# A change to a kernel

A Trainium2 kernel in raw Bass. Each change is traced through the code before it is run; then its result is given, and at the end why.

## The inputs

From the reference program:

~~~python
D_MODEL = 1024
BATCH = 1
SEQ = 512
DEPTH = 2
GRID_W = 64
CTX_LEN = 256
N_EVEN = (DEPTH + 1) // 2
N_ODD = DEPTH // 2
RNN_WIDTH = D_MODEL // 2
LRU_HEADS = 8
LRU_HEAD_DIM = RNN_WIDTH // LRU_HEADS
LRU_CONV = 4
LRU_C = 8.0
LRU_A_MIN = 0.9
LRU_A_MAX = 0.999
HYENA_WIDTH = D_MODEL // 2
HYENA_ORDER = 2
HYENA_SHORT_CONV = 3
FILTER_EMB = 33
FILTER_HIDDEN = 64
HYENA_DECAY_TARGET = 1e-2
HYENA_FAST_PCT = 0.3
HYENA_SLOW_PCT = 1.5
HYENA_SHIFT = 0.05
IN_WIDTH = 2 * RNN_WIDTH + (HYENA_ORDER + 1) * HYENA_WIDTH
CONF_KERNEL = 31
N_EXPERTS = 16
EC_CAPACITY = 2
EXPERT_FF = 1024
N_MOD = 6
EPS = 1e-6
DEPTH_2 = 1
N_MIXERS = 4
MIX_WIDTH = 256
HEAD_DIM = 64
N_HEADS = 4
NORM_EPS = 1e-6
NEG_INF = -1e30
GDN_CONV = 4
GDN_CHUNK = 64
SG_CHUNK = 128
SG_GROUPS = 4
SG_GROUP_DIM = MIX_WIDTH // SG_GROUPS
RWKV_DECAY_RANK = 64
RWKV_A_RANK = 64
RWKV_GN_EPS = 64e-5
RW_WIDTH = 3 * MIX_WIDTH + RWKV_DECAY_RANK + RWKV_A_RANK
NSA_KV_DIM = HEAD_DIM
NSA_CMP_LEN = 32
NSA_SEL_BLOCK = 64
def setup_inputs(seed=0):
    out = dict(first_inputs(seed))
    for name, value in second_inputs(seed + 1).items():
        if name != "x":
            out[name + "_2"] = value
    return out
def setup_inputs(seed=0):
    import zlib
    import numpy as np
    out = dict(_drawn_inputs(seed))
    spreads = {}
    factors = {'conv_a_b': 2.772,
     'lru_br': 51.932,
     'lru_bi': 27.395,
     'conv_b_b': 6.671,
     'filt_freq': 2.904,
     'cf_b1': 8.0,
     'cf_dw_b': 7.293,
     'cf_ln_b': 8.0,
     'cf_b2': 8.0,
     'sg_ln_gain_2': 4.685,
     'sg_ln_bias_2': 32.819,
     'sg_b_s_2': 3.004,
     'rw_w_up_2': 3.293,
     'rw_a0_2': 5.545,
     'rw_k_k_2': 136.26,
     'rw_k_a_2': 3.283,
     'rw_gn_bias_2': 8.0,
     'nsa_cmp_pos_2': 4.99,
     'gdn_norm_2': 2.736,
     'rw_gn_gain_2': 2.978}
    for name, (base, spread) in spreads.items():
        noise = np.random.default_rng([zlib.crc32(name.encode()), seed]).standard_normal(out[name].shape)
        drawn = base * np.exp(spread * noise) if base else spread * noise
        out[name] = jnp.asarray(drawn.astype(out[name].dtype))
    for name, factor in factors.items():
        out[name] = (out[name] * factor).astype(out[name].dtype)
    return out
~~~

## The kernel

This version passes the check below. Parts that the changes do not touch are left out, as marked.

~~~python
import itertools
import math
import numpy as np
import concourse.bass as bass
from concourse import mybir
F32 = mybir.dt.float32
ALU = mybir.AluOpType
ACT = mybir.ActivationFunctionType
AXX = mybir.AxisListType.X
P = 128
T = 512
D = 1024
# ... lines 13 to 26 left out
GRID_W = 64
# ... lines 28 to 31 left out
NCMP = T // 16 - 1
# ... lines 33 to 39 left out
QKV, GZ, SU, SV, SZ, RK, RZ, NQ, NKV, NZ, NPROJ = 0, 6, 8, 10, 12, 14, 21, 23, 25, 28, 30
# ... lines 41 to 108 left out
    rows = [p % 32 == 8 * i + 4 * (np.arange(P)[None, :] // 64) for i in range(4)]
# ... lines 110 to 136 left out
class Kernel:
# ... lines 138 to 157 left out
        self.bank = [nc.alloc_psum_tensor(f"bank{i}", [P, 512], F32) for i in range(8)]
# ... lines 159 to 164 left out
    def up(self, sem, name=None, step=1):
        s = self.sem(sem)
        self.count[sem] += step
        if name is not None:
            assert name not in self.counted, name
            self.counted[name] = (sem, self.count[sem])
        return s, step
    def at(self, name):
        sem, value = self.known[name] if self.known else ("vector", 1)
        return self.sem(sem), value
    def vec(self, ins, name=None):
        ins.then_inc(*self.up("vector", name))
        self.nc.vector.wait_ge(self.sems["vector"], self.count["vector"])
    def act(self, ins, name=None):
        ins.then_inc(*self.up("scalar", name))
        self.nc.scalar.wait_ge(self.sems["scalar"], self.count["scalar"])
    def mm(self, out, lhsT, rhs, start=True, stop=True):
        return self.nc.tensor.matmul(out, lhsT, rhs, start=start, stop=stop, skip_group_check=True)
    def turn(self, out, in_, n=P):
        return self.nc.tensor.transpose(out, in_, self.con("ident", 0, n, 0, n))
# ... lines 185 to 195 left out
    def blocks(self, name, i):
# ... lines 197 to 230 left out
def strips_tensor(k, name, c, kd, src, b):
# ... lines 232 to 234 left out
        ins = k.mm(k.bank[b][32 * g:32 * g + 32, 0:P], k.con("ones", 0, 32), src[:, g * P:(g + 1) * P], c == 0, c == kd - 1)
    ins.then_inc(*k.up("tensor", f"{name}.sum{c}"))
# ... lines 237 to 241 left out
def strips_vector(k, name, kd, b, i=0, eps=EPS):
    v, r = k.nc.vector, k.RT[:, i, :]
    v.wait_ge(*k.at(f"{name}.sum{kd - 1}"))
# ... lines 245 to 249 left out
    rows = k.RT[:, i, :] if rows is None else rows
# ... lines 251 to 264 left out
        k.vec(v.scalar_tensor_tensor(out=dst(c), in0=src(c), scalar=k.GA[:, slot, c:c + 1], in1=k.bank[b][:, :],
                                     op0=ALU.mult, op1=ALU.mult), f"{name}.scaled{c}")
# ... lines 267 to 273 left out
    for _ in stream:
# ... lines 275 to 285 left out
def project_steps(k, name, sources, free=(None, None)):
    p = k.nc.sync
    for i, src in enumerate(sources):
        last = f"{name}.mm{i - 2}" if i >= 2 else free[i]
        if last:
            p.wait_ge(*k.at(last))
# ... lines 292 to 381 left out
def pair_vector(k, f, name, i, gate, last, between=None):
# ... lines 383 to 414 left out
def dwconv_vector(k, dst, src, n, wname, w0, stride, ntap, lead, bname=None, b0=0, name=None):
    v, last = k.nc.vector, [j for j in range(ntap) if j != lead][-1]
# ... lines 417 to 421 left out
    for j in range(ntap):
        d = j - lead
        if d:
            lo, hi = max(0, -d), min(n, n - d)
# ... lines 426 to 441 left out
        k.vec(v.scalar_tensor_tensor(out=tmp3, in0=tmp3, scalar=1.0 / d, in1=tmp2, op0=ALU.add, op1=ALU.mult))
    k.vec(v.scalar_tensor_tensor(out=tmp, in0=tmp3, scalar=1.0, in1=tmp, op0=ALU.add, op1=ALU.mult))
    k.vec(v.tensor_scalar(x, x, 0.0, None, ALU.max))
    k.vec(v.scalar_tensor_tensor(out=x, in0=tmp, scalar=2.0, in1=x, op0=ALU.mult, op1=ALU.add), f"{name}.softplus")
# ... lines 446 to 452 left out
def adaln_sync(k, wm, lo, hi, free=()):
    p, slots = k.nc.sync, wm.shape[1]
    for n in range(lo, hi):
# ... lines 456 to 458 left out
        elif n - lo < len(free):
            p.wait_ge(*k.at(free[n - lo]))
        src = k.a["w_mod"][layer].rearrange("(k p) c -> k p c", p=P)[j % KD][:, (j // KD) * 2048:(j // KD + 1) * 2048]
        p.dma_start(wm[:, (n - lo) % slots, :], src).then_inc(*k.up(f"wm{lo}_{(n - lo) % slots}", f"ad.w{n}", 16))
# ... lines 463 to 479 left out
def turned_tensor(k, g, rows):
# ... lines 481 to 483 left out
        ins = k.turn(k.bank[4 + g % 2][:, j * P:(j + 1) * P], rows[:, j * P:(j + 1) * P])
    ins.then_inc(*k.up("tensor", f"ad.turned{g}"))
# ... lines 486 to 499 left out
def mods_vector(k, g):
    v, layer, i = k.nc.vector, g // 3, g % 3
    v.wait_ge(*k.at(f"ad.turned{g}"))
    turned = k.bank[4 + g % 2][:, :].rearrange("p (j q r) -> p q j r", q=4, r=32)
# ... lines 504 to 508 left out
    for _ in range(n):
# ... lines 510 to 514 left out
        self.both = at.sb("filt_both", [P, RW])
# ... lines 516 to 526 left out
        at = Place(k.nc, k.base)
# ... lines 528 to 575 left out
    for _ in range(count):
# ... lines 577 to 598 left out
    for c, _ in enumerate(rms_tensor(k, "rx", KD, T, 6)):
# ... lines 600 to 602 left out
    for j, _ in enumerate(bins_tensor(k, f, 0)):
# ... lines 604 to 607 left out
    for _ in taps_tensor(k, f, 1):
# ... lines 609 to 611 left out
    for _ in range(count):
        k.mm(k.bank[b][:, 0:NFIRST - 1], k.con("ones"), k.C[:, 0:NFIRST - 1])
def taps_tensor(k, f, o):
    t, bank = k.nc.tensor, k.bank
    for n in range(2):
# ... lines 617 to 623 left out
        cols = slice(n * P, (n + 1) * P)
# ... lines 625 to 631 left out
def bins_tensor(k, f, o):
    t, bank = k.nc.tensor, k.bank
    t.wait_ge(*k.at(f"sp.parts{o}.1"))
    for j in range(9):
# ... lines 636 to 638 left out
        if j < 8:
            part = f.parts[:, (0, 1, 2, 3)[j // 2], :, :]
# ... lines 641 to 657 left out
    k.vec(v.scalar_tensor_tensor(out=dst, in0=q, scalar=-c1, in1=dst, op0=ALU.mult, op1=ALU.add))
    k.vec(v.scalar_tensor_tensor(out=dst, in0=q, scalar=-(2 * math.pi - c1), in1=dst, op0=ALU.mult, op1=ALU.add))
    k.vec(v.tensor_scalar(dst, dst, 3.1415925, -3.1415925, ALU.min, ALU.max), name)
def opening_vector(k, m, f):
    v, bank, SPL = k.nc.vector, k.bank, k.SPL
# ... lines 663 to 699 left out
def mean_vector(k, name, kd, n, r, b):
    v = k.nc.vector
    v.wait_ge(*k.at(f"{name}.sum{kd - 1}"))
# ... lines 703 to 711 left out
    v, bank, q, parts = k.nc.vector, k.bank, f.q, f.parts
# ... lines 713 to 730 left out
    k.vec(k.nc.vector.scalar_tensor_tensor(out=dst, in0=src, scalar=k.GA[:, slot, c:c + 1], in1=r, op0=ALU.mult, op1=ALU.mult),
          f"{name}.scaled{c}")
def opening_scalar(k, m, f):
# ... lines 734 to 751 left out
    s.wait_ge(*k.at(f"rc.sum{KD - 1}"))
# ... lines 753 to 765 left out
def squares_scalar(k, name, src, chunks, n):
    s = k.nc.scalar
    for c in chunks:
        if c >= 2:
            s.wait_ge(*k.at(f"{name}.sum{c - 2}"))
# ... lines 771 to 783 left out
def block_sync(k, n):
    if n >= 2:
        k.nc.sync.wait_ge(*k.at(f"in{n - 2}.mm"))
    k.nc.sync.dma_start(k.W[:, n % 2, :, :], k.blocks("w_in", BLOCKS[n])).then_inc(*k.up(f"w{n % 2}", f"in{n}.w", 16))
def block_tensor(k, n, b, last=None):
    t = k.nc.tensor
    t.wait_ge(*k.at(f"in{n}.w"))
    if last:
        t.wait_ge(*k.at(last))
    for c in range(KD):
        ins = k.mm(k.bank[b][:, :], k.W[:, n % 2, c, :], k.H[:, c, :], c == 0, c == KD - 1)
# ... lines 795 to 801 left out
        ins = k.mm(k.bank[6][:, 0:TC], k.W[:, n % 2, c, :], m.xc[:, c, :], c == 0, c == KD - 1)
# ... lines 803 to 808 left out
def other_sync(k, m, u):
    p = k.nc.sync
    c, n, x, _, _ = unit_of(m, u)
# ... lines 812 to 816 left out
def unit_tensor(k, m, u):
    t, bank = k.nc.tensor, k.bank
    c, n, x, _, _ = unit_of(m, u)
# ... lines 820 to 831 left out
    s, bank = k.nc.scalar, k.bank
# ... lines 833 to 851 left out
    k.vec(v.scalar_tensor_tensor(out=s, in0=a, scalar=1.0, in1=s, op0=ALU.add, op1=ALU.mult))
    k.vec(v.scalar_tensor_tensor(out=h, in0=a, scalar=1.0, in1=h, op0=ALU.add, op1=ALU.mult))
# ... lines 854 to 870 left out
def hyena_turn_tensor(k, m, o):
    t, bank = k.nc.tensor, k.bank
# ... lines 873 to 882 left out
    ins.then_inc(*k.up("tensor", f"hy{o}.turned"))
def hyena_turn_scalar(k, m, o):
    k.nc.scalar.wait_ge(*k.at(f"hy{o}.turned"))
# ... lines 886 to 889 left out
    t, bank = k.nc.tensor, k.bank
# ... lines 891 to 901 left out
    v, bank, kf, sd = k.nc.vector, k.bank, m.kf, m.sd
# ... lines 903 to 915 left out
    t, bank = k.nc.tensor, k.bank
# ... lines 917 to 929 left out
    k.vec(v.scalar_tensor_tensor(out=front, in0=front, scalar=bias, in1=b[:, 0:TC], op0=ALU.mult, op1=ALU.add))
    k.vec(v.scalar_tensor_tensor(out=back, in0=back, scalar=bias, in1=b[:, 0:TC], op0=ALU.mult, op1=ALU.add))
# ... lines 932 to 936 left out
def out_sync(k, m, experts):
    p = k.nc.sync
    for i in range(KD):
# ... lines 940 to 954 left out
        p.dma_start(out_weights(k, m, i % 3), k.blocks("w_out", i)).then_inc(*k.up(f"wo{i % 3}", f"wo.w{i}", 16))
def out_half_tensor(k, m, i, q):
    for c in range(4 * q, 4 * q + 4):
        ins = k.mm(k.bank[4 + i % 4][:, :], out_weights(k, m, i % 3)[:, c, :], m.pr[:, 4 + c, :], c == 0, c == KD - 1)
# ... lines 959 to 984 left out
        k.vec(v.scalar_tensor_tensor(out=k.X[:, i, :], in0=k.bank[4 + i % 4][:, :], scalar=k.MOD[:, 0, 16 + i, 0:1],
                                     in1=k.X[:, i, :], op0=ALU.mult, op1=ALU.add), f"wo.out{i}")
# ... lines 987 to 992 left out
    rows = adaln_sync(k, m.filters.wm, KD, 2 * KD, [f"ad.row{n}" for n in (6, 7, 5)])
    for _ in range(3):
# ... lines 995 to 1004 left out
    rows = adaln_sync(k, m.wm, 2 * KD, NEARLY)
# ... lines 1006 to 1013 left out
        for _ in range(ROWS_WITH.get(n, 0)):
# ... lines 1015 to 1027 left out
    rows = adaln_tensor(k, m.wm, k.cs, 2 * KD, NEARLY, k.mrow)
# ... lines 1029 to 1061 left out
    rows = adaln_vector(k, 2 * KD, NEARLY)
# ... lines 1063 to 1125 left out
        L, at = f"_{layer}", Place(k.nc, k.base)
# ... lines 1127 to 1135 left out
        self.late, self.both = work[0:NE, 576:576 + CAP], work[0:NE, 640:640 + CAP]
# ... lines 1137 to 1141 left out
        self.pt, self.tok = k.R, k.mrow
# ... lines 1143 to 1162 left out
        up = [(i, q, e, j) for i in range(NPAIR) for e in range(2) for j in range(2) for q in (1, 3)]
# ... lines 1164 to 1185 left out
def experts_sync(k, m, early):
    p, last = k.nc.sync, len(m.order)
# ... lines 1188 to 1220 left out
def route_sums_tensor(k, m, c, squares):
# ... lines 1222 to 1230 left out
        ins = k.mm(b[:, P:P + NE], k.con("ones"), m.sh[:, :], False, True)
    ins.then_inc(*k.up("tensor", f"{m.name}.n.sum{c}"))
def route_tensor(k, m):
    t, bank, name = k.nc.tensor, k.bank, m.name
    t.wait_ge(*k.at(f"{name}.raw"))
    k.turn(bank[1][:, 0:P], m.raw[:, 0:P]).then_inc(*k.up("tensor", f"{name}.columns"))
# ... lines 1237 to 1241 left out
        ins = k.turn(bank[2][0:3 * NE, n * P:(n + 1) * P], flat[:, n * NE:(n + 3) * NE])
# ... lines 1243 to 1247 left out
    k.turn(bank[3][:, 0:NE], m.bars, NE).then_inc(*k.up("tensor", f"{name}.bars"))
# ... lines 1249 to 1266 left out
    s, bank, name = k.nc.scalar, k.bank, m.name
# ... lines 1268 to 1278 left out
def route_vector(k, m):
    v, bank, name, SM = k.nc.vector, k.bank, m.name, k.SM
    v.wait_ge(*k.at(f"{name}.n.sum{KD - 1}"))
# ... lines 1282 to 1334 left out
        ins = k.mm(b[:, 0:NE + 1], picked(m, i)[:, n, :, :].rearrange("p e c -> p (e c)"), m.told[:, n, :], n == 0, n == NT - 1)
# ... lines 1336 to 1344 left out
def give_vector(k, m, i):
    g = m.gate[:, i % 2, :]
    k.vec(k.nc.vector.tensor_scalar(m.pt[:, :], m.tok[:, :], g[:, 0:1], g[:, 1:2], ALU.is_equal, ALU.mult), f"{m.name}.pt{i}")
# ... lines 1348 to 1363 left out
def gather_tensor(k, m, i, h):
# ... lines 1365 to 1377 left out
    for c in range(4 * h, 4 * h + 4):
        dst = b[:, (c % 4) * P:(c % 4 + 1) * P]
        if fetched(i):
            ins = k.turn(dst, rows_of(m, i)[:, c * P:(c + 1) * P])
# ... lines 1382 to 1422 left out
def hidden_tensor(k, m, i, e):
    t, bank = k.nc.tensor, k.bank
    t.wait_ge(*k.at(f"{m.name}.hs{i}.{e}"))
    for c in range(4):
        ins = k.turn(bank[2 + e][:, c * P:(c + 1) * P], m.hs[:, e, c * P:(c + 1) * P])
    ins.then_inc(*k.up("tensor", f"{m.name}.hidden{i}.{e}"))
def hidden_scalar(k, m, i, e):
    k.nc.scalar.wait_ge(*k.at(f"{m.name}.hidden{i}.{e}"))
    k.act(k.nc.scalar.copy(m.hst[:, e, :, :], fm3(k.bank[2 + e][:, :], 4)), f"{m.name}.hst{i}.{e}")
def scatter_bank(k, i, c):
    return k.bank[4 + c % (4 if i == NPAIR - 1 else 2)]
def scatter_tensor(k, m, i, chunks=range(KD)):
    t, back = k.nc.tensor, 4 if i == NPAIR - 1 else 2
    t.wait_ge(*k.at(f"{m.name}.pt{i}"))
    for c in chunks:
# ... lines 1438 to 1440 left out
        k.mm(scatter_bank(k, i, c)[:, :], m.yy[:, c * P:(c + 1) * P], m.pt[:, :]).then_inc(
# ... lines 1442 to 1446 left out
        k.vec(v.scalar_tensor_tensor(out=k.X[:, c, :], in0=scatter_bank(k, i, c)[:, :], scalar=k.MOD[:, m.layer, 40 + c, 0:1],
                                     in1=k.X[:, c, :], op0=ALU.mult, op1=ALU.add), f"{m.name}.add{i}.{c}")
# ... lines 1449 to 1468 left out
def down_scalar(k, m, i, f):
    k.nc.scalar.wait_ge(*k.at(f"{m.name}.down{i}.{f}.1"))
    k.act(k.nc.scalar.copy(m.yy[:, 512 * f:512 * f + 512], k.bank[f][:, :]))
    for c in range(4 * f, 4 * f + 4):
        k.here_as(f"{m.name}.yy{i}.{c}", "scalar")
def down_part_scalar(k, m, i, f, g):
    o = 512 * f + 256 * g
    k.nc.scalar.wait_ge(*k.at(f"{m.name}.down{i}.{f}.1.{g}"))
    k.act(k.nc.scalar.copy(m.yy[:, o:o + 256], k.bank[1 + g][:, 0:256]))
# ... lines 1478 to 1480 left out
    t, bank = k.nc.tensor, k.bank
# ... lines 1482 to 1575 left out
        at = Place(k.nc, k.base)
        self.wm = at.sb("cf_wmod", [P, 8, 2048])
        low, at = at.then(), Place(k.nc, k.base + 14 * 8192)
# ... lines 1579 to 1585 left out
        self.rows = at.sb("cf_rows", [P, 512])
SEVEN = (1, 2, 3, 5, 6, 7)
EXPAND_BANKS = ((6, 7), (0, 1))
def expand_sync(k, m):
    for i in range(KD):
        if i >= 2:
            k.nc.sync.wait_ge(*k.at(f"c1.d{i - 2}"))
        for e in range(2):
            k.nc.sync.dma_start(m.fast.w[i % 2][:, e, :, :], k.blocks("cf_w1", i + KD * (1 - e))).then_inc(
# ... lines 1595 to 1633 left out
def expand_scalar(k, m):
    s, f, gs = k.nc.scalar, m.fast, m.gs
    for i in range(KD):
# ... lines 1637 to 1639 left out
        if i in SEVEN:
            k.act(s.copy(f.u[:, 1:3, :].rearrange("p e t -> p (e t)"), a[:, :]), f"c1.p{i}")
            s.wait_ge(*k.at(f"c1.b{i}"))
            k.act(s.copy(m.q[:, :], b[:, :]), f"c1.q{i}")
# ... lines 1644 to 1652 left out
def expand_vector(k, m):
    v, f, u, gs = k.nc.vector, m.fast, m.u, m.gs
    rows, half = T // GRID_W, (CF_K - 1) // 2
# ... lines 1656 to 1659 left out
    for i in range(KD):
# ... lines 1661 to 1675 left out
        k.vec(v.scalar_tensor_tensor(out=u[:, :], in0=m.v[:, :] if i in SEVEN else b[:, :], scalar=bias, in1=gs[:, :],
                                     op0=ALU.add, op1=ALU.mult), f"c1.mult{i}")
# ... lines 1678 to 1680 left out
        for d in range(-(rows - 1), rows):
            if d:
                lo, hi = max(0, -d * GRID_W), min(T, T - d * GRID_W)
                k.vec(v.scalar_tensor_tensor(out=y[:, lo:hi], in0=u[:, lo + d * GRID_W:hi + d * GRID_W], scalar=tap(d, i),
                                             in1=y[:, lo:hi], op0=ALU.mult, op1=ALU.add), f"cm.sq{i}" if d == rows - 1 else None)
def mixer1_sync(k, m, experts):
    rows = adaln_sync(k, m.wm, NEARLY, len(ROWS))
    for i, _ in enumerate(expand_sync(k, m)):
        for _ in range(2 if i < 4 else 0):
            next(rows)
    blocks = pairs_sync(k, m.fast, "c2", [k.blocks("cf_w2", c) for c in range(KD)], (f"c1.d{KD - 2}", f"c1.d{KD - 1}"))
    next(blocks)
    next(blocks)
# ... lines 1694 to 1696 left out
    for n in range(1, 5):
        k.nc.sync.wait_ge(*k.at(f"ad.row{NEARLY + KD + 2 * n - 1}"))
        unit_sync(k, experts, n)
        if n == 3:
            next(blocks)
    all_steps(blocks)
def mixer1_tensor(k, m, experts):
    t, bank = k.nc.tensor, k.bank
# ... lines 1705 to 1707 left out
    rows = adaln_tensor(k, m.wm, k.cs, NEARLY, len(ROWS), m.rows)
# ... lines 1709 to 1759 left out
def mixer1_vector(k, m, experts):
    v, bank = k.nc.vector, k.bank
# ... lines 1762 to 1765 left out
    v.wait_ge(*k.at(f"cm.sum{KD - 1}"))
# ... lines 1767 to 1790 left out
class Second:
    def __init__(self, k):
        at = Place(k.nc, k.base)
        self.pj = at.sb("proj2", [P, NPROJ, T])
        self.sl = at.sb("proj2_small", [96, T])
        self.ys = at.sb("mixer_out", [P, 8, T])
# ... lines 1797 to 1809 left out
        self.at, self.til, self.qt, self.aq, self.kh = (d.sb("delta_" + n, [P, 4, T]) for n in ("at", "til", "qt", "aq", "kh"))
        self.bv, self.aak, self.ark, self.vv, self.kv = (d.sb("delta_" + n, [P, 2, T]) for n in ("bv", "aak", "ark", "v", "kv"))
        self.lam = d.sb("delta_lam", [P, 4, NCH])
        self.z3, self.up = self.ys[:, 4, :], self.ys[:, 5, 0:256]
# ... lines 1814 to 1824 left out
        self.xc = n.sb("cmp_x", [P, 32, NCMP])
        self.hc = n.sb("cmp_h", [P, 32])
        self.sc = n.sb("scores", [P, 6, 512 + 384 + 32])
        self.pt = n.sb("scores_t", [P, 2, 8 * P])
# ... lines 1829 to 1831 left out
        self.mix = self.pj[:, 0:KD, :]
        self.wm = self.pj[:, 8:12, :].rearrange("p (s k) t -> p s (k t)", s=2).rearrange("p s (k c) -> p s k c", c=P)
        self.sg = self.pj[:, 12:20, :].rearrange("p (s q) t -> p s q t", s=2)
NPAIRS = NPROJ // 2
def fast_sync(k, m):
    p = k.nc.sync
    for i in range(NPAIRS):
        if i >= 2:
            p.wait_ge(*k.at(f"w2.d{i - 2}"))
        for e in range(2):
            p.dma_start(m.fw[:, i % 2, e, :, :], k.blocks("w_in_2", 2 * i + e)).then_inc(
# ... lines 1843 to 1879 left out
def fast_scalar(k, m):
    s, early = k.nc.scalar, early_scalar(k, m)
    s.wait_ge(*k.at("small.mm"))
    k.act(s.copy(m.sl[:, :], k.bank[6][0:96, :]), "small.raw")
    for i in range(1, NPAIRS):
# ... lines 1885 to 1888 left out
        k.act(s.copy(m.fu[:, 1 + i % 2, :], a[:, LOW]), f"w2.p{i}")
        next(early, None)
        s.wait_ge(*k.at(f"w2.c{i}"))
        k.act(s.copy(m.pj[:, 2 * i, LOW], a[:, LOW]), f"w2.c11.{i}")
# ... lines 1893 to 1901 left out
def fast_vector(k, m):
# ... lines 1903 to 1910 left out
    k.vec(v.tensor_copy(m.pj[:, 0, :], k.bank[0][:, :]), "w2.c11.0")
    small_vector(k, m)
    v.wait_ge(*k.at("w2.d0"))
    k.vec(v.tensor_copy(m.pj[:, 1, :], k.bank[1][:, :]), "w2.out0")
    for i in range(1, NPAIRS):
        a, b = k.bank[2 * (i % 2)], k.bank[2 * (i % 2) + 1]
        rows = m.pj[:, 2 * i:2 * i + 2, :].rearrange("p e t -> p (e t)")
# ... lines 1918 to 1930 left out
def early_vector(k, m):
    v, PJ, SL, SM = k.nc.vector, m.pj, m.sl, k.SM
# ... lines 1933 to 1955 left out
        k.vec(v.scalar_tensor_tensor(out=y, in0=lw, scalar=k.vector_of("rw_mu_2", c), in1=y, op0=ALU.mult, op1=ALU.add),
              f"rw.mixed{c}")
        if c % 2 or c == 6:
            yield
def early_scalar(k, m):
    s, PJ, SL, SM = k.nc.scalar, m.pj, m.sl, k.SM
# ... lines 1962 to 1983 left out
ORDER = [NPROJ + 8 * q + m for m in range(KD) for q in range(4)]
# ... lines 1985 to 1987 left out
class Gates:
    def __init__(self, k, m):
        PJ = m.pj
# ... lines 1991 to 1997 left out
def gates_sync(k, g):
    p = k.nc.sync
    for j in range(FAST):
        p.wait_ge(*k.at(f"gates.mm{j - 2}" if j >= 2 else "small.mm"))
        p.dma_start(k.W[:, j % 2, :, :], k.blocks("w_in_2", ORDER[j])).then_inc(*k.up(f"w{j % 2}", f"gates.w{j}", 16))
    for i in range(NFAST):
        p.wait_ge(*k.at(f"gates.d{i - 2}" if i >= 2 else f"gates.mm{FAST - 1}" if i else "inverse.vector"))
        for e in range(2):
            p.dma_start(g.w[i % 2][:, e, :, :], k.blocks("w_in_2", ORDER[FAST + 2 * i + e])).then_inc(
                *k.up(f"gates_w{i % 2}{e}", f"gates.pw{i}.{e}", 16))
    p.wait_ge(*k.at(f"gates.d{NFAST - 2}"))
    for j in range(LATE, len(ORDER)):
        p.dma_start(g.block(k, j), k.blocks("w_in_2", ORDER[j])).then_inc(*k.up(f"gates_w0{j % 2}", f"gates.w{j}", 16))
# ... lines 2011 to 2075 left out
def gate_pair_scalar(k, g, i):
# ... lines 2077 to 2084 left out
    k.act(s.copy(g.p, k.bank[3][:, LOW]), f"gates.p{i}")
# ... lines 2086 to 2177 left out
def head_strips_tensor(k, m, name, i, after, src, b, last):
    t = k.nc.tensor
    t.wait_ge(*k.at(after))
    for g in range(4):
        ins = k.mm(k.bank[b][32 * g:32 * g + 32, 0:P], m.heads[:, 32 * i:32 * i + 32], src[:, g * P:(g + 1) * P], i == 0, last)
    if last:
# ... lines 2184 to 2202 left out
def head_centre_vector(k, name, i, x, b):
    v = k.nc.vector
    v.wait_ge(*k.at(f"{name}.sum{i}"))
# ... lines 2206 to 2217 left out
def to_rows_tensor(k, name, b, src, dst=HALVES):
# ... lines 2219 to 2221 left out
    ins.then_inc(*k.up("tensor", f"{name}.turned"))
    yield
def to_rows_scalar(k, name, b, dst):
    yield
    k.nc.scalar.wait_ge(*k.at(f"{name}.turned"))
    k.act(k.nc.scalar.copy(dst, k.bank[b][:, :]), f"{name}.rows")
def squares_of(m):
    return m.kh[:, 0, :], m.kh[:, 1, :], m.bv[:, 0, :], m.bv[:, 1, :]
def gdn_prepare_tensor(k, m, filler):
    t, bank, PJ, SL = k.nc.tensor, k.bank, m.pj, m.sl
# ... lines 2232 to 2238 left out
    head_spread_tensor(k, m, "gp", 0, m.ys[:, 1, :], 1)
    head_spread_tensor(k, m, "gp", 1, m.ys[:, 1, :], 2)
    yield
    t.wait_ge(*k.at("gp.scaled1"))
    head_spread_tensor(k, m, "gp", 2, m.ys[:, 1, :], 1)
    head_spread_tensor(k, m, "gp", 3, m.ys[:, 1, :], 2)
    yield
    for p in range(2):
        q, key, val = PJ[:, p, :], PJ[:, 2 + p, :], PJ[:, 4 + p, :]
# ... lines 2248 to 2252 left out
        for _ in range(5 - 2 * p):
# ... lines 2254 to 2259 left out
        yield from to_rows_tensor(k, f"gp{p}.bv", 1, val, OTHERS)
# ... lines 2261 to 2263 left out
def gdn_prepare_scalar(k, m, filler):
    s, PJ, SL, SM = k.nc.scalar, m.pj, m.sl, k.SM
# ... lines 2266 to 2274 left out
    for p in range(2):
# ... lines 2276 to 2281 left out
        for _ in range(5 - 2 * p):
# ... lines 2283 to 2287 left out
def gdn_prepare_vector(k, m):
    v, bank, PJ, SL, SM = k.nc.vector, k.bank, m.pj, m.sl, k.SM
# ... lines 2290 to 2293 left out
    head_root_vector(k, m, "gp", m.rt[:, 0, :], m.ys[:, 1, :])
# ... lines 2295 to 2302 left out
    for p in range(2):
        q, key, val = PJ[:, p, :], PJ[:, 2 + p, :], PJ[:, 4 + p, :]
# ... lines 2305 to 2321 left out
        k.vec(v.tensor_tensor(val, val, BB, ALU.mult), f"gp{p}.bv")
# ... lines 2323 to 2332 left out
def gdn_finish_tensor(k, m):
    constants_tensor(k, 1, 6)
    head_strips_tensor(k, m, "gf", 0, "gf.sq0", m.sc[:, 0, 0:T], 0, False)
    head_strips_tensor(k, m, "gf", 1, "gf.sq1", m.sc[:, 1, 0:T], 0, True)
    yield
    yield
    head_spread_tensor(k, m, "gf", 0, m.sc[:, 2, 0:T], 0)
    yield
    k.nc.tensor.wait_ge(*k.at("gf.scaled0"))
    head_spread_tensor(k, m, "gf", 1, m.sc[:, 2, 0:T], 0)
    yield
def gdn_finish_scalar(k, m):
    for p in range(2):
        head_square_scalar(k, f"gf.sq{p}", "states.scalar", m.sc[:, p, 0:T], m.ys[:, p, :])
# ... lines 2347 to 2351 left out
def gdn_finish_vector(k, m):
# ... lines 2353 to 2355 left out
    head_root_vector(k, m, "gf", m.rt[:, 0, :], m.sc[:, 2, 0:T])
    yield
    for p in range(2):
        y = m.ys[:, p, :]
        head_scaled_vector(k, "gf", p, y, k.vector_of("gdn_norm_2"), 0)
        k.vec(v.tensor_tensor(y, y, m.pj[:, GZ + p, :], ALU.mult))
        yield
def rwkv_prepare_tensor(k, m):
    t, bank, PJ = k.nc.tensor, k.bank, m.pj
# ... lines 2365 to 2370 left out
    for p in range(2):
        r, key, val = PJ[:, RK + p, :], PJ[:, RK + 2 + p, :], PJ[:, RK + 4 + p, :]
# ... lines 2373 to 2376 left out
        head_spread_tensor(k, m, "rp", p, m.ys[:, 0, :], 6)
# ... lines 2378 to 2388 left out
        yield from to_rows_tensor(k, f"rp{p}.vv", 6, val)
# ... lines 2390 to 2397 left out
def rwkv_prepare_scalar(k, m):
    s, bank, PJ = k.nc.scalar, k.bank, m.pj
# ... lines 2400 to 2425 left out
def rwkv_prepare_vector(k, m):
    v, bank, PJ = k.nc.vector, k.bank, m.pj
# ... lines 2428 to 2430 left out
    head_root_vector(k, m, "rp", m.rt[:, 1, :], m.ys[:, 0, :])
    for p in range(2):
        r, key, val = PJ[:, RK + p, :], PJ[:, RK + 2 + p, :], PJ[:, RK + 4 + p, :]
# ... lines 2434 to 2448 left out
        k.vec(v.tensor_tensor(m.ys[:, 6 + p, :], bank[4][:, :], val, ALU.mult))
# ... lines 2450 to 2463 left out
        v.wait_ge(*k.at(f"rp{p}.vv.turned"))
# ... lines 2465 to 2478 left out
def rwkv_finish_tensor(k, m):
    for p in range(2):
        yield from head_sums_tensor(k, f"rf.sum{p}", f"rf.centred{p - 1}" if p else "states.scalar", m.ys[:, 4 + p, :], 4)
    k.nc.tensor.wait_ge(*k.at("rf.centred1"))
    for p in range(2):
        head_strips_tensor(k, m, "rf", p, f"rf.sq{p}", m.pj[:, 12 + p, :], 4, p == 1)
    yield
    yield
    head_spread_tensor(k, m, "rf", 0, m.pj[:, 14, :], 4)
    yield
    k.nc.tensor.wait_ge(*k.at("rf.scaled0"))
    head_spread_tensor(k, m, "rf", 1, m.pj[:, 14, :], 4)
    yield
def rwkv_finish_scalar(k, m):
    for p in range(2):
        head_square_scalar(k, f"rf.sq{p}", f"rf.centred{p}", m.pj[:, 12 + p, :], m.ys[:, 4 + p, :])
# ... lines 2495 to 2500 left out
def rwkv_finish_vector(k, m):
    v = k.nc.vector
    for p in range(2):
        head_centre_vector(k, "rf", p, m.ys[:, 4 + p, :], 4)
# ... lines 2505 to 2507 left out
    head_root_vector(k, m, "rf", m.rt[:, 1, :], m.pj[:, 14, :])
    yield
    for p in range(2):
        y = m.ys[:, 4 + p, :]
        head_scaled_vector(k, "rf", p, y, k.vector_of("rw_gn_gain_2", p), 4)
        k.vec(v.scalar_tensor_tensor(out=y, in0=y, scalar=k.vector_of("rw_gn_bias_2", p), in1=m.ys[:, 6 + p, :],
                                     op0=ALU.add, op1=ALU.add))
        k.vec(v.tensor_tensor(y, y, m.pj[:, RZ + p, :], ALU.mult))
        yield
OTHERS = HALVES[::-1]
class Deltas:
    def __init__(self, k, m):
        PJ = m.pj
# ... lines 2521 to 2524 left out
def products_tensor(k, *products):
    last = {}
    for n in range(NCH):
        c = slice(n * CH, (n + 1) * CH)
        for name, b, left, right, change in products:
            for r, o in zip(HALVES, OTHERS if change else HALVES):
                last[name] = k.mm(k.bank[b][o, c], left[r, c], right[r, c])
            if n == NCH - 1:
                last[name].then_inc(*k.up("tensor", name))
# ... lines 2534 to 2540 left out
def levels_tensor(k, m, d):
    t = k.nc.tensor
    for p in range(4):
# ... lines 2544 to 2550 left out
        ins.then_inc(*k.up("tensor", f"lv0.turned{p}"))
# ... lines 2552 to 2571 left out
def levels_scalar(k, m, d):
    s = k.nc.scalar
    for lv in range(1, LEVELS):
        for p in range(4):
            s.wait_ge(*k.at(f"lv{lv}.m{p}"))
            k.act(s.copy(d.mm[:, p, :], k.bank[p][:, :]), f"lv{lv}.mm{p}")
def levels_vector(k, m, d):
# ... lines 2579 to 2582 left out
    for p in range(4):
        v.wait_ge(*k.at(f"lv0.turned{p}"))
# ... lines 2585 to 2638 left out
def chunks_scalar(k, m, d, filler):
    s = k.nc.scalar
    for n in range(NCH):
        c, ob = slice(n * CH, (n + 1) * CH), k.bank[(2, 4)[n % 2]]
        for _ in range(3):
            next(filler, None)
        s.wait_ge(*k.at(f"ch.o{n}"))
        for p, y in enumerate((0, 1, 4, 5)):
            k.act(s.copy(m.ys[:, y, c], ob[:, p * CH:(p + 1) * CH]), f"ch.y{n}" if p == 3 else None)
# ... lines 2648 to 2670 left out
def spatial_tensor(k, m, filler):
    t, bank, PJ = k.nc.tensor, k.bank, m.pj
    squares = (m.tmp, k.R)
    for c in range(2):
        all_steps(head_sums_tensor(k, f"sp.sum{c}", "sp.gelu", PJ[:, SV + c, :], c))
# ... lines 2676 to 2681 left out
    for c in range(2):
        head_spread_tensor(k, m, "sp", c, m.ys[:, 0, :], c)
        next(filler, None)
    t.wait_ge(*k.at("sp1"))
    for n in range(NT):
        if n >= 2:
            t.wait_ge(*k.at(f"sp.v{n - 2}"))
        for c in range(2):
            ins = k.turn(bank[1 + n % 2][:, c * P:(c + 1) * P], PJ[:, SV + c, n * P:(n + 1) * P])
        ins.then_inc(*k.up("tensor", f"sp.turned{n}"))
# ... lines 2692 to 2695 left out
    for c in range(2):
        for j, r in enumerate(HALVES):
            k.mm(fm3(bank[4 + c][r, :], NT), k.con("ones", 0, 64, 0, 1),
                 m.bs[:, 2 * c + j, :].unsqueeze(1).broadcast_to([1, NT, P]), True, False)
        for n in range(NT):
            for j, r in enumerate(HALVES):
# ... lines 2702 to 2706 left out
def spatial_scalar(k, m, filler):
    s, a, PJ = k.nc.scalar, k.a, m.pj
# ... lines 2709 to 2715 left out
    for _ in range(5):
# ... lines 2717 to 2720 left out
    for z in (RZ, NZ):
        k.act(s.activation(PJ[:, z:z + 2, :], PJ[:, z:z + 2, :], ACT.Silu), "sp.silu" if z == NZ else None)
# ... lines 2723 to 2725 left out
def spatial_vector(k, m):
    v, bank, PJ = k.nc.vector, k.bank, m.pj
# ... lines 2728 to 2732 left out
    head_root_vector(k, m, "sp", m.rt[:, 0, :], m.ys[:, 0, :])
    for c in range(2):
        head_scaled_vector(k, "sp", c, PJ[:, SV + c, :], k.vector_of("sg_ln_gain_2", c), c)
    for n in range(NT):
        v.wait_ge(*k.at(f"sp.turned{n}"))
        k.vec(v.tensor_copy(m.vt[:, n, :], bank[1 + n % 2][:, 0:256]), f"sp.v{n}")
    v.wait_ge(*k.at("sp.silu"))
    for c in range(2):
        y = m.ys[:, 2 + c, :]
# ... lines 2742 to 2745 left out
UNITS = [(n // 2, n % 2, 2 * (n % 3)) for n in range(2 * NT)]
FIRST = ((0, 2), (1, 5))
NBANKS = (1, 2, 5, 6)
def keys_tensor(k, m):
    t, bank, PJ = k.nc.tensor, k.bank, m.pj
    yield
    t.wait_ge(*k.at("ky.sigmoid"))
    for n in range(NT):
        b = bank[NBANKS[n]]
        for q in range(2):
            k.turn(b[:, q * P:(q + 1) * P], PJ[:, NKV + 1 + q, n * P:(n + 1) * P])
        ins = k.turn(b[:, 256:352], m.sl[:, n * P:(n + 1) * P], 96)
    ins.then_inc(*k.up("tensor", "ky.turned"))
# ... lines 2759 to 2764 left out
    for j in range(32):
        for r in HALVES:
            ins = k.mm(bank[1][r, 0:NCMP], m.cw[r, j, :], m.xc[r, j, :], j == 0, j == 31)
# ... lines 2768 to 2771 left out
    for r in HALVES:
        k.mm(bank[2][r, 0:NCMP], m.cw2[0:64, :], m.hc[0:64, 0:NCMP])
    k.mm(bank[5][0:NCMP, 0:HD], m.hc[64:128, 0:NCMP], m.cw2[64:128, :]).then_inc(*k.up("tensor", "ky.compressed"))
    yield
def keys_scalar(k, m):
# ... lines 2777 to 2784 left out
    k.act(s.activation(m.hc[:, 0:NCMP], k.bank[1][:, 0:NCMP], ACT.Gelu_apprx_tanh), "ky.gelu")
    yield
    yield
def keys_vector(k, m):
    v, bank, PJ = k.nc.vector, k.bank, m.pj
# ... lines 2790 to 2793 left out
    for c in range(2):
        for e, r in enumerate(HALVES):
# ... lines 2796 to 2798 left out
    v.wait_ge(*k.at("ky.turned"))
# ... lines 2800 to 2808 left out
    for h in range(2):
        src = KC[:, 16 * h:16 * h + 16 * NCMP].rearrange("p (n j) -> p j n", j=16)
        k.vec(v.tensor_tensor(m.xc[:, 16 * h:16 * h + 16, :], src,
                              m.cp[:, 16 * h:16 * h + 16].unsqueeze(2).broadcast_to([P, 16, NCMP]), ALU.add), "ky.x" if h else None)
# ... lines 2813 to 2817 left out
    k.vec(v.tensor_copy(m.kc[:, 0:NCMP], bank[2][:, 0:NCMP]))
    k.vec(v.tensor_copy(m.vc[0:NCMP, :], bank[5][0:NCMP, 0:HD]))
def blocks_of(m, c):
    n1, n2 = c + 1, min(c + 1, 3)
    b = [(j * P, P, m.vs[:, j, 0, :]) for j in range(n1)]
    b += [(512 + j * P, P, m.vs[:, c + 1 - n2 + j, 1, :]) for j in range(n2)]
    return n1, n2, b + [(896, NCMP, m.vc[0:NCMP, :])]
def spans_of(c):
    return (0, (c + 1) * P), (512, 512 + min(c + 1, 3) * P), (896, 896 + NCMP)
def score_banks(k, n, e):
    if n < 2:
        return k.bank[FIRST[n][e]], k.bank[FIRST[n][e]], P
    return k.bank[2 * e], k.bank[2 * e + 1], 0
def scores_tensor(k, m, n):
    t, bank = k.nc.tensor, k.bank
    c, hp, _ = UNITS[n]
    n1, n2, _ = blocks_of(m, c)
    q = m.pj[:, NQ + hp, c * P:(c + 1) * P]
    if n >= 2:
        t.wait_ge(*k.at(f"at{n - 1}.biased1.2"))
    if n == 2:
        for j in range(LATE, len(ORDER)):
            t.wait_ge(*k.at(f"gates.open{j}"))
    for e, r in enumerate(HALVES):
        k.mm(score_banks(k, n, e)[0][:, 0:n1 * P], q[r, :], m.ks[r, 0:n1 * P])
    for e, r in enumerate(HALVES):
        _, b, o = score_banks(k, n, e)
        k.mm(b[:, o:o + n2 * P], q[r, :], m.kw[r, (c + 1 - n2) * P:(c + 1) * P], o == 0)
# ... lines 2846 to 2871 stand in the diff
    scores_tensor(k, m, 0)
    scores_tensor(k, m, 1)
    for _ in range(4):
        next(filler, None)
    turned_weights_tensor(k, m, 0)
    all_steps(filler)
    scores_tensor(k, m, 2)
    mixed_tensor(k, m, 0)
    for n in range(1, last + 1):
        turned_weights_tensor(k, m, n)
        if n + 2 <= last:
            scores_tensor(k, m, n + 2)
        elif n + 1 == last:
            t.wait_ge(*k.at("mg.w0"))
            t.wait_ge(*k.at(f"at{last}.biased1.2"))
            branch_tensor(k, m, 0, 0)
            branch_tensor(k, m, 0, 1)
        else:
            branch_tensor(k, m, 0, 2)
        mixed_tensor(k, m, n)
def biased_vector(k, m, n):
    v, bank = k.nc.vector, k.bank
    c, hp, u = UNITS[n]
    (_, n1), (_, n2), _ = spans_of(c)
# ... lines 2896 to 2898 left out
    for e in range(2):
        (b0, b1, o), sc, ms = score_banks(k, n, e), m.sc[:, u + e, :], m.ms[:, u + e, :]
        slope = SLOPES[2 * hp + e]
        for b, dst, ps, far in ((0, sc[:, 0:n1], b0[:, 0:n1], k.con("dist", 384 - P * c, n1)),
                                (1, sc[:, 512:512 + n2], b1[:, o:o + n2], k.con("distw", 384 - n2, n2)),
                                (2, sc[:, 896:896 + NCMP], b1[:, 384:384 + NCMP], cd[:, c, 0:NCMP])):
            k.vec(v.tensor_tensor_reduce(out=dst, in0=ps, in1=far, scale=slope, scalar=3e38, op0=ALU.add, op1=ALU.min,
                                         accum_out=ms[:, b:b + 1]), f"at{n}.biased{e}.{b}")
def weights_vector(k, m, n):
    v = k.nc.vector
    c, hp, u = UNITS[n]
    tot = m.ms[:, u:u + 2, 3:6]
    v.wait_ge(*k.at(f"at{n}.exp"))
    k.vec(v.reciprocal(tot, tot))
    k.vec(v.tensor_tensor(tot, tot, m.gt[:, c, 6 * hp:6 * hp + 6].rearrange("p (h b) -> p h b", b=3), ALU.mult))
    for b, (lo, hi) in enumerate(spans_of(c)):
        if hi - lo <= P:
            x = m.sc[:, u:u + 2, lo:hi]
            k.vec(v.tensor_tensor(x, x, tot[:, :, b:b + 1].broadcast_to([P, 2, hi - lo]), ALU.mult),
                  f"at{n}.weights" if b == 2 else None)
        else:
            for e in range(2):
                x = m.sc[:, u + e, lo:hi]
                k.vec(v.tensor_scalar(x, x, m.ms[:, u + e, 3 + b:4 + b], None, ALU.mult))
def out_heads_vector(k, m, n):
    v = k.nc.vector
# ... lines 2925 to 2931 stand in the diff
    biased_vector(k, m, 1)
    weights_vector(k, m, 0)
    all_steps(filler)
    for n in range(last + 1):
        if n + 1 <= last:
            weights_vector(k, m, n + 1)
        if n + 2 <= last:
            biased_vector(k, m, n + 2)
        out_heads_vector(k, m, n)
def exponentials_scalar(k, m, n):
    s = k.nc.scalar
    c, hp, u = UNITS[n]
    for e in range(2):
        for b, (lo, hi) in enumerate(spans_of(c)):
            x = m.sc[:, u + e, lo:hi]
            s.wait_ge(*k.at(f"at{n}.biased{e}.{b}"))
            k.act(s.activation(x, x, ACT.Exp, scale=-1.0, bias=m.ms[:, u + e, b:b + 1], accum_out=m.ms[:, u + e, 3 + b:4 + b]),
# ... lines 2949 to 2963 stand in the diff
    for _ in range(4):
        next(filler, None)
    turned_weights_scalar(k, m, 0)
    all_steps(filler)
    for n in range(1, len(UNITS)):
        if n + 1 < len(UNITS):
            exponentials_scalar(k, m, n + 1)
        turned_weights_scalar(k, m, n)
def merge_sync(k, m):
    p = k.nc.sync
    for j in range(len(ORDER) - 2, len(ORDER)):
        p.wait_ge(*k.at(f"gates.stored{j}"))
    for c in range(KD):
        if c >= 2:
            p.wait_ge(*k.at(f"mg.y{c - 2}.3"))
        p.dma_start(m.wm[:, c % 2, :, :], k.blocks("w_branch", c)).then_inc(*k.up(f"merge_w{c % 2}", f"mg.w{c}", 16))
        if c >= 2:
            p.wait_ge(*k.at(f"mg.out{c - 2}"))
        p.dma_start(m.sg[:, c % 2, :, :], k.a["gates"][4 * c:4 * c + 4].rearrange("q p t -> p q t")).then_inc(
            *k.up(f"merge_g{c % 2}", f"mg.g{c}", 16))
def branch_tensor(k, m, c, q):
    for i in range(2):
        ins = k.mm(k.bank[4 * (c % 2) + q][:, :], m.wm[:, c % 2, 2 * q + i, :], m.ys[:, 2 * q + i, :], i == 0, i == 1)
# ... lines 2987 to 3009 left out
def second_sync(k, m):
# ... lines 3011 to 3016 left out
    last = f"gates.mm{len(ORDER) - 1}"
    all_steps(pairs_sync(k, m.fast, "w3", [k.blocks("w_out_2", i) for i in range(KD)], (last, last)))
# ... lines 3019 to 3093 left out
def two_sums_tensor(k, e, c):
# ... lines 3095 to 3098 left out
    ins.then_inc(*k.up("tensor", f"n1.sum{c}"))
def two_norms_vector(k):
    v, bank, r = k.nc.vector, k.bank, k.RT[:, 0, :]
    v.wait_ge(*k.at(f"n1.sum{KD - 1}"))
# ... lines 3103 to 3119 left out
def second_vector(k, m):
# ... lines 3121 to 3131 left out
    for _ in range(4 * EARLY):
# ... lines 3133 to 3200 left out
def arrange(inp):
# ... lines 3202 to 3237 left out
    cols = np.r_[0:768, 776:3592, 3604:7956]
    f["w_in_2"] = weight_blocks(w2[:, cols])
# ... lines 3240 to 3250 left out
def program(make, shapes):
    known, nc = {}, None
    for _ in range(2):
# ... lines 3254 to 3271 left out
~~~

## The check

Each version is built for the chip and then run in the instruction-level simulator with its race detector on. The run must end, and the outputs must be finite and agree with the reference within bounds. A version can fail by a data race, a semaphore race, a deadlock, NaN or inf, wrong values, a read of memory that it has not written, or a refusal by the build. The simulator fills memory that was never written with NaN and refuses most reads of bytes that still belong to an earlier tile.

## Change 1, to the kernel above

~~~diff
--- before.py
+++ after.py
@@ -2846,26 +2846,35 @@
     for e, r in enumerate(HALVES):
         ins = k.mm(score_banks(k, n, e)[1][:, 384:384 + NCMP], q[r, :], m.kc[r, 0:NCMP], n >= 2)
     ins.then_inc(*k.up("tensor", f"at{n}.scores"))
+def parts_of(m, n):
+    last = len(blocks_of(m, UNITS[n][0])[2]) - 1
+    return [(e, o, min(o + 4, last + 1), o == last) for e in range(2) for o in range(0, last + 1, 4)]
+def part_number(m, n, i):
+    return sum(len(parts_of(m, x)) for x in range(n)) + i
 def turned_weights_tensor(k, m, n):
-    t, bank = k.nc.tensor, k.bank
-    c, hp, u = UNITS[n]
+    t, (c, hp, u) = k.nc.tensor, UNITS[n]
+    blocks = blocks_of(m, c)[2]
     t.wait_ge(*k.at(f"at{n}.weights"))
-    for e in range(2):
-        for j, (o, w, _) in enumerate(blocks_of(m, c)[2]):
-            if n and e == 1 and j == 4:
-                t.wait_ge(*k.at(f"at{n - 1}.out"))
-            ins = k.turn(bank[4 + 2 * e + j // 4][0:w, (j % 4) * P:(j % 4 + 1) * P], m.sc[:, u + e, o:o + w])
-        ins.then_inc(*k.up("tensor", f"at{n}.turned{e}"))
+    for i, (e, lo, hi, _) in enumerate(parts_of(m, n)):
+        x = part_number(m, n, i)
+        if x >= 3:
+            t.wait_ge(*k.at(f"at.part{x - 3}"))
+        for j in range(lo, hi):
+            o, w, _ = blocks[j]
+            ins = k.turn(k.bank[4 + x % 3][0:w, (j - lo) * P:(j - lo + 1) * P], m.sc[:, u + e, o:o + w])
+        ins.then_inc(*k.up("tensor", f"at.turned{x}"))
+def mixed_bank(k, n):
+    return k.bank[7][:, (n % 2) * P:(n % 2 + 1) * P]
 def mixed_tensor(k, m, n):
-    t, bank = k.nc.tensor, k.bank
+    t = k.nc.tensor
     c, hp, u = UNITS[n]
     blocks = blocks_of(m, c)[2]
-    t.wait_ge(*k.at(f"at{n}.pt1"))
-    if n:
-        t.wait_ge(*k.at(f"at{n - 1}.out"))
+    t.wait_ge(*k.at(f"at.part{part_number(m, n + 1, 0) - 1}"))
+    if n >= 2:
+        t.wait_ge(*k.at(f"at{n - 2}.out"))
     for j, (o, w, val) in enumerate(blocks):
         for e, r in enumerate(HALVES):
-            ins = k.mm(bank[7][r, 0:P], val, m.pt[0:w, e, j * P:(j + 1) * P], j == 0, j == len(blocks) - 1)
+            ins = k.mm(mixed_bank(k, n)[r, :], val, m.pt[0:w, e, j * P:(j + 1) * P], j == 0, j == len(blocks) - 1)
     ins.then_inc(*k.up("tensor", f"at{n}.mixed"))
 def attention_tensor(k, m, filler):
     t, last = k.nc.tensor, len(UNITS) - 1
@@ -2925,7 +2934,7 @@
     c, hp, u = UNITS[n]
     cols = slice(c * P, (c + 1) * P)
     v.wait_ge(*k.at(f"at{n}.mixed"))
-    k.vec(v.tensor_tensor(m.ys[:, 6 + hp, cols], k.bank[7][:, 0:P], m.pj[:, NZ + hp, cols], ALU.mult), f"at{n}.out")
+    k.vec(v.tensor_tensor(m.ys[:, 6 + hp, cols], mixed_bank(k, n), m.pj[:, NZ + hp, cols], ALU.mult), f"at{n}.out")
 def attention_vector(k, m, filler):
     last = len(UNITS) - 1
     biased_vector(k, m, 0)
@@ -2949,15 +2958,11 @@
                   f"at{n}.exp" if e and b == 2 else None)
 def turned_weights_scalar(k, m, n):
     s = k.nc.scalar
-    c, hp, u = UNITS[n]
-    j = len(blocks_of(m, c)[2]) - 1
-    for e in range(2):
-        bb, pt = (k.bank[4 + 2 * e], k.bank[5 + 2 * e]), m.pt[:, e, :]
-        s.wait_ge(*k.at(f"at{n}.turned{e}"))
-        for o in range(0, j, 4):
-            w = min(4, j - o)
-            k.act(s.copy(pt[:, o * P:(o + w) * P], bb[o // 4][:, 0:w * P]))
-        k.act(s.copy(pt[0:NCMP, j * P:(j + 1) * P], bb[j // 4][0:NCMP, (j % 4) * P:(j % 4 + 1) * P]), f"at{n}.pt{e}")
+    for i, (e, lo, hi, alone) in enumerate(parts_of(m, n)):
+        x = part_number(m, n, i)
+        rows = NCMP if alone else P
+        s.wait_ge(*k.at(f"at.turned{x}"))
+        k.act(s.copy(m.pt[0:rows, e, lo * P:hi * P], k.bank[4 + x % 3][0:rows, 0:(hi - lo) * P]), f"at.part{x}")
 def attention_scalar(k, m, filler):
     exponentials_scalar(k, m, 0)
     exponentials_scalar(k, m, 1)
~~~

### Trace

**1. The diff, hunk by hunk.**
- Hunk 1a: new `parts_of` and `part_number` split each unit's blocks into groups of four per `e`, numbered globally as `x`.
- Hunk 1b: `turned_weights_tensor` transposes into `bank[4 + x % 3]` instead of banks 4 to 7. It waits on `at.part{x - 3}`, increments `at.turned{x}` and drops the wait on `at{n - 1}.out`.
- Hunk 1c: `mixed_bank` is bank 7, columns `(n % 2) * P` onward. `mixed_tensor` waits on the unit's last part and on `at{n - 2}.out` instead of `at{n - 1}.out`.
- Hunk 2: `out_heads_vector` reads `mixed_bank(k, n)`.
- Hunk 3: `turned_weights_scalar` makes one copy per part from `bank[4 + x % 3]` into `m.pt`, named `at.part{x}`, with `rows = NCMP if alone else P`.

**2. Parts by hand.** `m.vt[:, n, :]` and `NBANKS[n]` fit `NT` = 4 (T/P), so there are 8 units and `c = n // 2`. The block count is `n1 + n2 + 1`.
- c=0: 3 blocks, `last` = 2. One part per `e`: (0,3), `alone` false.
- c=1: 5 blocks, `last` = 4. Parts (0,4) and (4,5), the second alone.
- c=2: 7 blocks, `last` = 6. Parts (0,4) and (4,7), neither alone.
- c=3: n1 = 4, n2 = 3, so 8 blocks, `last` = 7. Parts (0,4) and (4,8), neither alone.

Units 0 and 1 take x = 0,1 and x = 2,3. Units 2 to 7 take four parts each, x = 4 to 27. For n = 7, `part_number(m, 8, 0) - 1` = 27, which is counted. `m.pt` holds `8 * P` columns and `hi * P` is at most 1024, so it stays in bounds.

**3. Does a copy read PSUM rows that the transposes did not write?** The last block is `(896, NCMP, ...)` with NCMP = 31, so its transpose writes `[0:31, ...]` only. When that block is not alone, the copy takes `[0:P, 0:(hi - lo) * P]`.
- x=0: bank 4, columns 256:384, rows 31 to 127 are read but not written by this part.
- x=1: the same in bank 5.
- c=3: columns 384:512.

The banks are fixed tensors, `nc.alloc_psum_tensor(f"bank{i}", [P, 512], F32)`, not tiles, so no earlier tile owns those bytes. They were filled earlier over all partitions and columns: `out_half_tensor` writes `k.bank[4 + i % 4][:, :]`. The stale values land in `m.pt` rows 31 and up of the last block. `mixed_tensor` reads `m.pt[0:w, ...]` with w = 31 there. The bytes were written before and are never consumed, so this closes.

**4. Ring over banks 4, 5, 6: write after read.** Part x overwrites the bank that part x−3 copied out, and `t.wait_ge(*k.at(f"at.part{x - 3}"))` orders it. While TensorE writes bank `4 + x % 3`, ScalarE can only be reading parts x−1 or x−2, which are in the other two banks. Each copy waits on `at.turned{x}`.

**5. First uses, x = 0, 1, 2, which have no ring wait.**
- x=0 and x=1 follow `at0.weights`. `weights_vector(k, m, 0)` comes after `biased_vector(k, m, 1)`, which reads banks 1 and 5 (`FIRST`). `k.vec` waits on each instruction, so bank 5 is free for x=1.
- x=2 (bank 6) and x=3 (bank 4) belong to unit 1 and follow `at1.weights`. On VectorE that comes after `all_steps(filler)`, and on TensorE after its own filler.
- The rest of the filler's TensorE steps, after the first four, run after `turned_weights_tensor(k, m, 0)`. Bank 4 holds x=0, as it held `e = 0` before. Bank 5 now holds `e = 1` in place of bank 6. The filler's own waits are in lines left out, so nothing is concluded from them.

**6. Deadlock?** In unit 2, TensorE issues x=4,5,6,7 and waits on parts 1,2,3,4. ScalarE runs `exponentials_scalar(k, m, n + 1)` before `turned_weights_scalar(k, m, n)`, so part 4 comes after the exponentials of unit 3.
- Those need `at3.biased`, which needs scores of unit 3. TensorE issues these in trip n=1, before `turned_weights_tensor(k, m, 2)`.
- On VectorE, `biased_vector(k, m, 3)` is in trip n=1, after `out_heads_vector(0)`, which needs `mixed_tensor(0)`, and after `weights_vector(2)`.

All of these precede TensorE's wait. The same shape holds to n=6, and n=7 has no exponentials before it. No cycle forms.

**7. `m.pt` write after read.** ScalarE copies unit n after `at.turned{x}`, which rides on a transpose issued after `mixed_tensor(k, m, n - 1)`. The Trainium skill's "TensorE: Matmul & The Clock Gate" states that matmuls start and end in program order, and a transpose is a matmul. The reads of `m.pt` by unit n−1 are therefore complete. `at.part` of the last part covers the earlier copies because `k.act` waits after each one.

**8. Accumulation flags in bank 7.** Group n starts with `j == 0` for both halves, in different quadrants, and ends before group n+1 starts. The next start clears the bits but not the data, so unit n's result stays readable. The values hold.

**9. Bank 7: TensorE write against VectorE read.** `mixed_tensor(k, m, 1)` writes bank 7, columns 128:256, on all four quadrants. `out_heads_vector(k, m, 0)` reads bank 7, columns 0:128, on all 128 partitions. With `if n >= 2`, unit 1 waits on no `out` at all. Is the read ordered before the write by another path? TensorE's waits between `mixed_tensor(0)` and `mixed_tensor(1)`, apart from the older `at.part0`, are:
- `at1.weights`. The VectorE trip n=0 order is `weights_vector(1)`, `biased_vector(2)`, `out_heads_vector(0)`, so this falls before the read.
- `at2.biased1.2` in `scores_tensor(k, m, 3)`, also before the read.
- `at.part3`. ScalarE reached it through `exponentials_scalar(2)`, which waits only on `at2.biased{e}.{b}`, again before the read.

No printed path reaches `at0.out`. In general `mixed_tensor(n)` learns of `at{n}.weights`, `at{n+1}.biased1.2` and `at{n-2}.out`, while `out_heads_vector(n-1)` follows all three on VectorE. The removed wait `at{n - 1}.out` was the ordering, together with the one at `e == 1 and j == 4`.

The bytes are disjoint. The Trainium skill's "PSUM — Partial Sum Buffer" states that two engines on one bank and quadrant collide even at disjoint columns, and that guarding must be by bank, not by address. The read starts right after `at2.biased1.2`, which also releases `scores_tensor(3)` and then `mixed_tensor(1)`. The two accesses are close in time and unordered, and this recurs for every n from 1 to 7.

**10. Remaining places.**
- `branch_tensor(k, m, 0, q)` writes banks 0 to 2 under unchanged waits.
- The names `at{n}.pt{e}` and `at{n}.turned{e}` are gone. No printed line still uses them, and lines left out are not judged.
- ScalarE reading PSUM and TensorE transposing into PSUM are legal operands. No space is added.

**11. Weighing.** The over-wide copy of step 3 reads bytes that were written earlier and are not consumed. Steps 4, 6, 7 and 8 close. Step 9 stands on the printed lines: a TensorE write and a VectorE read of bank 7, same quadrants, with nothing ordering them. The forecast is a PSUM bank conflict reported as a data race, first between `mixed_tensor(1)` and `out_heads_vector(0)`. A pass remains possible only if the detector compares bytes rather than banks.

Verdict before the run: it fails with a data race (chance of passing: 17 in 100).

### Result

The version failed with a data race.

~~~text
PsumBankConflict: PSUM bank conflict (core 0): PE WRITE(bank7) and the earlier DVE READ(bank7) both use PSUM bank 7, partitions 0-31, and nothing orders them: the earlier instruction is DVE instruction #1604 and engine PE is only synchronized with DVE instructions through #1603.
Prior Instruction I-3987 : DVE TensorTensor wait:S[tensor]>=942 out=[dt.float32@mixer_out_119_set+3072:[[4096, 128], [1, 128]]] in=[dt.float32@bank7_set:[[512, 128], [1, 128]], dt.float32@proj2_117_set+14336:[[15360, 128], [1, 128]]] op=AluOpType.mult  update:S[vector]++1
Current Instruction I-14539 :  PE Matmult wait:S[scalar]>=716 out=[dt.float32@bank7_set+128:[[512, 64], [1, 128]]] in=[dt.float32@scores_t_153_set:[[2048, 128], [1, 128]], dt.float32@vs_144_set:[[512, 128], [1, 64]]] start_tensor_calc=True stop_tensor_calc=False tile_size=(128, 64) tile_position=(0, 0) 
~~~

## Trying a fix

Step 9 found it: DVE #1604 is `out_heads_vector(0)`; PE, writing `bank7_set+128` in `mixed_tensor(1)`, is synchronized only through #1603, `at2.biased1.2`; scalar>=716 is `at.part3`. The weakened `n - 2` wait must again be `n - 1`; banks 0 to 6 are already used.

~~~diff
--- before.py
+++ after.py
@@ -2871,6 +2871,6 @@
     blocks = blocks_of(m, c)[2]
     t.wait_ge(*k.at(f"at.part{part_number(m, n + 1, 0) - 1}"))
-    if n >= 2:
-        t.wait_ge(*k.at(f"at{n - 2}.out"))
+    if n:
+        t.wait_ge(*k.at(f"at{n - 1}.out"))
     for j, (o, w, val) in enumerate(blocks):
         for e, r in enumerate(HALVES):
~~~

Every write of bank 7 by `mixed_tensor(n)` now follows the read in `out_heads_vector(n - 1)`. VectorE reaches that read after `weights_vector(n)` and, up to n = 6, `biased_vector(n + 1)`, whose scores TensorE issued before the wait, so no cycle forms. The three-bank ring, the merged copies and the early transposes stay, and no space is added. The remaining risk is a conflict in later units or in the left-out merge, which the stopped run may have hidden; the ring's waits make that unlikely. Chance of passing: 88 in 100.

The patched version passed the check.

The run confirms that the restored wait removes the conflict and that no second fault shows in the check; the patched version was not run on a chip. It cures the fault, and the ring over banks 4 to 6 stays. It gives up the overlap of unit n's mixing matmuls with unit n−1's read. The column halves of `mixed_bank` remain, though they no longer buy that overlap.

## Why change 1 failed

The rule is the one in the Trainium skill's "PSUM — Partial Sum Buffer": two engines on one bank and quadrant collide even at disjoint columns, so guarding goes by bank and quadrant, not by address. Before the change, `if n: t.wait_ge(*k.at(f"at{n - 1}.out"))` in `mixed_tensor` kept the pair apart. A chip would be harmed if the two accesses overlap in time: that page reports status 1004 and wrong data for the colliding read.

The trace in hindsight. Step 9 decided it, and what it says of the listed TensorE waits before `mixed_tensor(1)` holds. Its general form is wrong for n = 1, which has no wait on `at{n-2}.out`, and for n = 7: there is no `at8.biased1.2`, and the other two waits still do not reach `at6.out`. The doubt in step 11 is settled: for two engines' accesses to PSUM the detector compares bank and quadrant, not bytes. The patched version keeps the wide copy of step 3, the ring over banks 4 to 6 and the column halves of bank 7, so the check accepts all three; that settles nothing about the chip. Step 5 left the filler's waits to left-out lines, step 10 left uses of the old names unjudged, and step 2 inferred `NT` = 4; the passing run shows no fault from any of them.

To carry over. When a change double-buffers a PSUM result by splitting one bank into column halves and relaxes a wait from n−1 to n−2, check whether the next matmul and the previous read still share a bank and quadrant. If they do, the matmul must still be ordered after the previous read, by that wait or by another path.
